# A change to a kernel

A Trainium2 kernel in raw Bass. Each change is traced through the code before it is run; then its result is given, and at the end why.

## The inputs

From the reference program:

~~~python
D_MODEL = 1024
BATCH = 1
SEQ = 256
DEPTH = 1
CHUNK = 64
NORM_EPS = 1e-5
SB_HEADS = 8
SB_HEAD_DIM = 64
SB_WIDTH = SB_HEADS * SB_HEAD_DIM
Q_BLOCK = 128
POOL_WINDOWS = (2, 4, 8, 16)
POOL_GROUPS = len(POOL_WINDOWS)
POOL_GROUP_DIM = 128
POOL_WIDTH = POOL_GROUPS * POOL_GROUP_DIM
MIX_WIDTH = SB_WIDTH + POOL_WIDTH
IN_PROJ_WIDTH = 3 * SB_WIDTH + POOL_WIDTH
N_EXPERTS = 32
TOP_K = 4
D_FF = D_MODEL
SWIGLU_LIMIT = 7.0
SWIGLU_ALPHA = 1.702
EXPERT_BLOCK = 256
kernel_name = "stickbreak_pool_hybrid_moe"
_drawn_inputs = setup_inputs
def setup_inputs(seed: int = 0) -> dict:
    key = jax.random.key(seed)
    ks = jax.random.split(key, 17)
    f32 = jnp.float32
    nrm = lambda k, shape, s: jax.random.normal(k, shape, f32) * s
    L = DEPTH
    return {
        "x": jax.random.normal(ks[0], (BATCH, SEQ, D_MODEL), f32),
        "norm1_g": 1.0 + nrm(ks[1], (L, D_MODEL), 0.02),
        "w_in": nrm(ks[2], (L, D_MODEL, IN_PROJ_WIDTH), D_MODEL ** -0.5),
        "sb_norm_g": 1.0 + nrm(ks[3], (L, SB_WIDTH), 0.02),
        "w_pool": nrm(ks[4], (L, POOL_GROUPS, POOL_GROUP_DIM, POOL_GROUP_DIM), POOL_GROUP_DIM ** -0.5),
        "pool_scale": 1.0 + nrm(ks[5], (L, POOL_GROUPS, POOL_GROUP_DIM), 0.02),
        "w_out": nrm(ks[6], (L, MIX_WIDTH, D_MODEL), MIX_WIDTH ** -0.5),
        "norm2_g": 1.0 + nrm(ks[7], (L, D_MODEL), 0.02),
        "w_router": nrm(ks[8], (L, D_MODEL, N_EXPERTS), D_MODEL ** -0.5),
        "b_router": nrm(ks[9], (L, N_EXPERTS), 0.01),
        "w_gate_up": nrm(ks[10], (L, N_EXPERTS, D_MODEL, 2 * D_FF), D_MODEL ** -0.5),
        "b_gate_up": nrm(ks[11], (L, N_EXPERTS, 2 * D_FF), 0.02),
        "w_down": nrm(ks[12], (L, N_EXPERTS, D_FF, D_MODEL), D_FF ** -0.5),
        "b_down": nrm(ks[13], (L, N_EXPERTS, D_MODEL), 0.02),
        "final_norm_g": 1.0 + nrm(ks[14], (D_MODEL,), 0.02),
    }
def setup_inputs(seed=0):
    import zlib
    import numpy as np
    out = dict(_drawn_inputs(seed))
    spreads = {}
    factors = {'b_router': 2.869, 'b_gate_up': 6.653, 'b_down': 7.547, 'final_norm_g': 2.869}
    for name, (base, spread) in spreads.items():
        noise = np.random.default_rng([zlib.crc32(name.encode()), seed]).standard_normal(out[name].shape)
        drawn = base * np.exp(spread * noise) if base else spread * noise
        out[name] = __import__('jax').numpy.asarray(drawn.astype(out[name].dtype))
    for name, factor in factors.items():
        out[name] = (out[name] * factor).astype(out[name].dtype)
    return out
~~~

## The kernel

This version passes the check below. Parts that the changes do not touch are left out, as marked.

~~~python
from contextlib import ExitStack
import concourse.bass as bass
from concourse import mybir
F32 = mybir.dt.float32
I32 = mybir.dt.int32
BF16 = mybir.dt.bfloat16
ALU = mybir.AluOpType
ACT = mybir.ActivationFunctionType
AX_X = mybir.AxisListType.X
P = 128
EPS = 1e-5
TOP_K = 4
# ... lines 13 to 15 left out
SLOTS = 64
SENTINEL = 2.0e38
TAKEN = 3.0e38
def build(nc, x, norm1_g, w_in, sb_norm_g, w_pool, pool_scale, w_out, norm2_g, w_router, b_router,
          w_gate_up, b_gate_up, w_down, b_down, final_norm_g, out):
    _, S, D = x.shape
# ... lines 22 to 25 left out
    _, NG, GC, _ = w_pool.shape
    HD = 64
    TT = S // P
    KD = D // P
# ... lines 30 to 32 left out
    assert (S, D, F, NIN, NE, SBW, NG, GC) == (256, 1024, 1024, 2048, 32, 512, 4, 128)
    CHUNK = 2048
    RING = 16
    UP_CHUNKS = KD
    DOWN_CHUNKS = KF // 2
    PER_EXPERT = UP_CHUNKS + DOWN_CHUNKS
    BODY = 4
    PAIRS = 5
    FIRST = 2 + 2 * PAIRS
    NLOOP = (NE - FIRST) // BODY
    PER_PAIR, PER_BODY = 2 * PER_EXPERT, BODY * PER_EXPERT
    EXTRA = 6
    PLACES = RING + EXTRA
    FRONT, LATE = [12, 13, 14, 15, 0, 1], [RING + 4, RING + 5]
    BACK = [*range(2, 8), *range(RING, RING + 4), *range(8, 12)]
    ONCE, SIXTH, ONCE_PLACE = 7, 6, PLACES
    FIRST_PLACES = FRONT + [RING + 5, ONCE_PLACE] + BACK + LATE
    SHARED, LAST = 5, 11
    PAIR_PLACES = (FRONT + BACK + LATE)[0::2] + [(FRONT + BACK)[2 * SHARED]]
    ROUND_OF = (0, 1, 2, 3, 8, 9, 4, LAST)
    ROUND = [PAIR_PLACES[p] for p in ROUND_OF]
    QUAD = 4
    assert len(FIRST_PLACES) == PER_PAIR and sorted(ROUND) == list(range(0, RING, 2))
    assert PER_BODY % RING == 0 and UP_CHUNKS == 8 and DOWN_CHUNKS == 4 and (NE - FIRST) % BODY == 0
# ... lines 57 to 63 stand in the diff
    SINGLE_LOAD = 0
    FIRST_PAIR = [(r, c) for r in range(2) for c in range(UP_CHUNKS)]
    FIRST_PAIR += [(r, UP_CHUNKS + c) for r in range(2) for c in range(DOWN_CHUNKS)]
    def first_signals(pair, chunks=PER_PAIR):
        return sum(FIRST_PLACES[n] // 2 == pair for n in range(chunks)
                   if n not in (SIXTH, ONCE) and (n in SINGLE or n % 2 == 0))
    def pair_sem(p):
        return PAIR_PLACES[p & ~1 if p % 6 < UP_CHUNKS // 2 else p] // 2
    def pair_signal(p):
# ... lines 73 to 90 stand in the diff
        slot = slot_of(m)
        c = m % PER_EXPERT
        if c < UP_CHUNKS:
            return slot // QUAD * 2 if c % QUAD == 0 else None
        return slot // 2
    def ring_signals(pair):
# ... lines 97 to 103 stand in the diff
        "wgu": w_gate_up.rearrange("l e d f -> (l e d) f"),
        "wd": w_down.rearrange("l e f d -> (l e f) d"),
        "bgu": b_gate_up.rearrange("l e (r c) -> (l e) r c", c=HALF),
    }
    with ExitStack() as ctx:
# ... lines 109 to 112 left out
        ring = sb("ring", [P, RING * CHUNK])
        w_qk = ring[:, 0:4 * CHUNK].rearrange("p (k n) -> p k n", k=KD)
        w_v = ring[:, 4 * CHUNK:6 * CHUNK].rearrange("p (k n) -> p k n", k=KD)
        w_u = ring[:, 6 * CHUNK:8 * CHUNK].rearrange("p (k n) -> p k n", k=KD)
        w_o = ring[:, 8 * CHUNK:12 * CHUNK].rearrange("p (k n) -> p k n", k=KD)
# ... lines 118 to 126 left out
        scat_one = [late[:, 3584 + S * r:3584 + S * (r + 1)] for r in range(2)]
        area = sb("area", [P, 10240])
        def part(lo, n, a=None):
            v = area[:, lo:lo + n]
            return v if a is None else v.rearrange("p (a b) -> p a b", a=a)
        hT = part(0, KD * S, KD)
        mixT = [xn[:, 1, S * j:S * (j + 1)] for j in range(4)] + [part(S * j, S) for j in range(4)]
        qkT = part(2048, 2048, 8)
        vtok = part(4096, TT * SBW, TT)
        uT = part(5120, NG * (S + 16), NG)
        lw = [part(6208 + 768 * i, 768, 2) for i in range(2)]
        aw = [part(7744 + 768 * i, 768, 2) for i in range(2)]
        win = [part(9280 + 272 * i, 272) for i in range(2)]
        sq = part(9824, S)
        h2T = part(0, KD * S, KD)
        xT = part(0, 1024, KD)
# ... lines 143 to 149 stand in the diff
            c = HALF * (r ^ half)
            return wide[half * SLOTS:(half + 1) * SLOTS, c:c + HALF]
# ... lines 152 to 162 left out
        roots = bias[:, 0:S]
        spread = [bias[:, S + tt * P:S + (tt + 1) * P] for tt in range(TT)]
        row_of, sel = sb("row_of", [P, 2]), sb("sel", [P, P])
        vecs = sb("vecs", [16, P])
        vecT = sb("vecT", [P, 24])
        ident = sb("ident", [P, P])
        masks = sb("masks", [P, 4 * P])
        negtri, negones, before, headmean = [masks[:, P * i:P * (i + 1)] for i in range(4)]
# ... lines 171 to 178 left out
        gateT, bdown, fg = xT[:, 0:2, :], wrouter[:].rearrange("p k e -> p (k e)"), vecs[0:8, :]
        many = [part(0, 4 * S, 4), masks[:].rearrange("p (a b) -> p a b", a=2),
                small.rearrange("p (a b) -> p a b", a=2)]
        iota = sb("iota", [P, S])
# ... lines 183 to 190 left out
        bank = [acc[:, b // 2, (b % 2) * HALF:(b % 2 + 1) * HALF] for b in range(4)]
        bank += [ctx.enter_context(nc.psum_tensor(f"bank{i}", [P, HALF], F32)) for i in range(4, 8)]
        G1, SBG, PSC = vecT[:, 0:8], vecT[:, 8:12], vecT[:, 12:16]
        G2 = vecT[:, 16:24]
        def d_step(src, k):
            return src[:, k * P:(k + 1) * P]
        def by_steps(cols):
            return cols.rearrange("p (q s) -> p s q", s=QUAD)
# ... lines 199 to 203 left out
        vecs_in = [sem(f"vecs_in{i}") for i in range(4)]
# ... lines 205 to 209 left out
        chunk_in = [sem(f"chunk_in{i}") for i in range(PLACES // 2)]
        pickr_ok, diag_ok, lg_s = map(sem, ("pickr_ok", "diag_ok", "lg_s"))
        bias_in = sem("bias_in")
        chunks_used = sem("chunks_used")
# ... lines 214 to 217 left out
        vec_t, vec_c, g1_c = sem("vec_t"), sem("vec_c"), sem("g1_c")
        warm = sem("warm")
        ssq, rtd, rinv, spread_ok, roots_ok, roots_c = map(
            sem, ("ssq", "rtd", "rinv", "spread_ok", "roots_ok", "roots_c"))
# ... lines 222 to 283 left out
        def _(sp):
# ... lines 285 to 289 left out
            for w, col, done in ((w_v, 2 * SBW, wv_in), (w_u, 3 * SBW, wu_in)):
                for c in range(2):
                    sp.dma_start(w[:, 4 * c:4 * c + 4, :],
                                 w_in[0, c * HALF:(c + 1) * HALF, col:col + SBW].rearrange(
                                     "(k p) n -> p k n", p=P)).then_inc(done, 16)
# ... lines 295 to 299 left out
            def load_two(e, c, s, done=None):
                src = rows_of(e, c, 2)
                dst = pair_place(s).rearrange("p (s f) -> p s f", s=src.shape[1])
                sp.dma_start(dst, src).then_inc(chunk_in[s // 2 if done is None else done], 16)
            def load_one(e, c, s, done=None):
                src = rows_of(e, c, 1)
                dst = place(s).rearrange("p (s f) -> p s f", s=src.shape[1])
                sp.dma_start(dst, src).then_inc(chunk_in[s // 2] if done is None else done, 16)
# ... lines 308 to 310 left out
            def free_first(n):
                s = slot_of(n, "first")
                if 0 <= s < 4:
                    sp.wait_ge(qk_ok, 1)
                elif s == 4:
                    sp.wait_ge(v_ok, 1)
                elif s == 6:
                    sp.wait_ge(u_ok, 2)
                elif s == RING:
# ... lines 320 to 322 left out
                elif s == RING + 2:
                    sp.wait_ge(ms_ok, NPAIR)
                elif s in (8, 10):
                    sp.wait_ge(wo_half, 1 + (s - 8) // 2)
                elif s == 11:
                    sp.wait_ge(wo_ok, 4)
                elif s == RING + 4:
# ... lines 330 to 337 stand in the diff
                    free_first(n)
                    load_two(*chunk(n), slot_of(n, "first"))
                load_once(0)
                for n in (20, 21, 22):
                    free_first(n)
                    load_one(*chunk(n), slot_of(n, "first"))
                sp.wait_ge(lg_ok, 2)
                load_once(1)
                for h in range(2):
                    sp.wait_ge(chunks_used, h + 1)
                    load_one(2, h, PAIR_PLACES[0] + h)
                for p in range(1, LAST):
                    sp.wait_ge(chunks_used, 1 + max(n for n in range(PER_PAIR)
                                                    if FIRST_PLACES[n] // 2 == PAIR_PLACES[p] // 2))
                    load_pair(2, p)
# ... lines 353 to 380 stand in the diff
                load_pair(e, LAST)
                for j in (4, 5):
                    sp.wait_ge(chunks_used, e * PER_EXPERT + 2 * ROUND_OF[j] + 2)
# ... lines 384 to 399 stand in the diff
            with sp.Fori(0, NLOOP - 2) as i:
                for r in range(BODY):
# ... lines 402 to 415 stand in the diff
                else:
                    for n in range(2):
                        sp.wait_ge(chunks_used, base + m + n + 1 - RING)
                        src = rows_of(NE - 1, c + n, 1)
                        dst = place(slot_of(m) + n).rearrange("p (s f) -> p s f", s=src.shape[1])
                        sp.dma_start(dst, src).then_inc(
                            last_in[(m - LAST_SINGLE) // 2] if n else chunk_in[slot_of(m) // 2], 16)
# ... lines 423 to 428 left out
        def _(pool):
            g = nc.gpsimd
            g.memset(ident[:], 0.0).then_inc(pool_c, 1)
# ... lines 432 to 434 left out
            g.affine_select(ident[:], ident[:], compare_op=ALU.not_equal, fill=1.0, base=0,
                            pattern=[[-1, P]], channel_multiplier=1).then_inc(consts, 1)
            g.affine_select(negtri[:], negtri[:], compare_op=ALU.is_ge, fill=0.0, base=0,
                            pattern=[[-1, P]], channel_multiplier=1).then_inc(consts, 1)
            g.affine_select(before[:], before[:], compare_op=ALU.is_gt, fill=0.0, base=0,
                            pattern=[[1, P]], channel_multiplier=-1).then_inc(consts, 1)
            g.iota(iota[:], pattern=[[1, S]], base=0, channel_multiplier=0,
                   allow_small_or_imprecise_dtypes=True).then_inc(iota_f, 1)
            g.iota(row_of[:], pattern=[[-32, 2]], base=0, channel_multiplier=1,
                   allow_small_or_imprecise_dtypes=True).then_inc(row_c, 1)
            for tt in range(TT):
                g.iota(gtab[:, tt, :, 2], pattern=[[0, NE // 2 + 1]], base=tt * P,
# ... lines 447 to 453 left out
            for gr in range(NG):
                pool.wait_ge(u_c, gr // 2 + 1)
                src = uT[:, gr, :]
                for lev in range(gr + 1):
# ... lines 458 to 463 left out
                    g.tensor_tensor(dst[:, 16:16 + S], src[:, 16:16 + S], src[:, 16 - w:16 - w + S],
# ... lines 465 to 468 left out
        def _(act):
            a = nc.scalar
            for i, (src, lo, n) in enumerate(((norm1_g, 0, 8), (sb_norm_g, 8, 4),
# ... lines 472 to 478 stand in the diff
            for tt in range(TT):
                act.wait_ge(tr, 2 * tt + 2)
                for k in range(4):
                    a.activation(hT[:, 4 + k, tt * P:(tt + 1) * P],
                                 bank[5 + 2 * tt][:, k * P:(k + 1) * P], ACT.Copy,
                                 scale=G1[:, 4 + k:5 + k]).then_inc(tr_a, 1)
# ... lines 485 to 490 left out
            act.dma_start(wpool[:], w_pool[0].rearrange("g c d -> c g d")).then_inc(wpool_in, 16)
            act.dma_start(wrouter[:].rearrange("p (c s) e -> p c s e", s=4), w_router[0].rearrange(
# ... lines 493 to 498 stand in the diff
                    cols = slice(hf * HALF, (hf + 1) * HALF)
                    a.activation(step_cols(tt, hf * HALF, HALF), by_steps(xn[:, tt, cols]), ACT.Copy).then_inc(ssq, 1)
# ... lines 501 to 520 left out
            def square_out(j):
                act.wait_ge(o_c, j + 1)
                if j >= 1:
# ... lines 524 to 529 stand in the diff
                                 ACT.Copy, scale=PSC[:, g:g + 1]).then_inc(poolT_ok, 1)
            def head_root(j):
                act.wait_ge(ms_ok, j + 1)
                lo = 0 if j >= 2 else S
                a.activation(head_rms(j), bank[4 + j % 2][:, lo:lo + S], ACT.Sqrt,
# ... lines 535 to 602 left out
            def rows_out(used, r):
                act.wait_ge(chunks_used, used)
                lo = (r % 2) * SLOTS
                a.activation(ypair[lo:lo + SLOTS, 0:HALF], BY[0:SLOTS, :], ACT.Copy).then_inc(y_lo, 1)
            def fast_expert(e, r, gains=False):
                fast_sigmoid(e)
                if gains:
                    last_gains()
                fast_hidden(e)
                rows_out((e + 1) * PER_EXPERT, r)
            with act.If(crowded):
# ... lines 614 to 627 left out
                act.wait_ge(chunk_in[(RING + 4) // 2], 16)
# ... lines 629 to 636 left out
            with act.Else():
# ... lines 638 to 655 left out
                act.wait_ge(chunks_used, NE * PER_EXPERT - DOWN_CHUNKS)
                a.activation(ylast(0, 0), BY[0:SLOTS, :], ACT.Copy).then_inc(y30, 1)
                act.wait_ge(chunks_used, NE * PER_EXPERT)
# ... lines 659 to 674 left out
        def _(dve):
# ... lines 676 to 700 left out
            dve.wait_ge(row_c, 1)
            v.tensor_scalar(row_of[64:P, :], row_of[64:P, :], -64.0, None, ALU.add).then_inc(row_c, 1)
# ... lines 703 to 709 stand in the diff
                v.tensor_tensor(
                    hT[:, k:k + n, tt * P:(tt + 1) * P],
                    bank[4 + 2 * tt][:, k * P:(k + n) * P].rearrange("p (k t) -> p k t", k=n),
                    G1[:, k:k + n].unsqueeze(2).to_broadcast([P, n, P]), ALU.mult).then_inc(g1_c, 1)
# ... lines 714 to 716 left out
            for tt in range(TT):
                dve.wait_ge(rtd, tt + 1)
                v.reciprocal(stat[:, 2 + tt:3 + tt], stat[:, 2 + tt:3 + tt]).then_inc(rinv, 1)
# ... lines 720 to 729 stand in the diff
            for b in range(2):
                v.scalar_tensor_tensor(out=qkT[:, 2 * b:2 * b + 2, :],
# ... lines 732 to 738 left out
            def frames_out(b):
                dve.wait_ge(u_ok, b + 1)
                v.tensor_tensor(uT[:, 2 * b:2 * b + 2, 16:16 + S],
# ... lines 742 to 763 left out
            def heads_out(j):
                dve.wait_ge(o_ok, j + 1)
                v.tensor_copy(mixT[j], bank[4 + j % 2][:, 0:S]).then_inc(o_c, 1)
            def pool_mix(g):
# ... lines 768 to 770 left out
                dve.wait_ge(win_out, g + 1)
                v.scalar_tensor_tensor(out=uT[:, g, 16:16 + S], in0=w[:, 16:16 + S],
# ... lines 773 to 778 stand in the diff
            dve.wait_ge(consts, 5)
            v.tensor_copy(before_b[:], before[:]).then_inc(wrouter_c, 1)
            v.reduce_sum(stack[:], ident[:].rearrange("p (a e) -> p e a", a=4), AX_X).then_inc(
# ... lines 782 to 896 left out
            def gathered(q, kh, ready, done, src=BM):
                dve.wait_ge(ready, q + 1)
                v.tensor_tensor(xT[:, 4 * kh:4 * kh + 4, :],
                                src[:].rearrange("p (k t) -> p k t", k=4),
                                G2[:, 4 * kh:4 * kh + 4].unsqueeze(2).to_broadcast([P, 4, P]),
                                ALU.mult).then_inc(done, 1)
# ... lines 903 to 914 left out
            def gathered_first(k, n, src, ready, nth, done):
                dve.wait_ge(ready, nth)
                lo = k % 4 * P
                v.tensor_tensor(xT[:, k:k + n, :],
                                src[:, lo:lo + n * P].rearrange("p (k t) -> p k t", k=n),
                                G2[:, k:k + n].unsqueeze(2).to_broadcast([P, n, P]),
                                ALU.mult).then_inc(done, 1)
# ... lines 922 to 940 left out
            def gate_rows():
                dve.wait_ge(gT_ok, 1)
                v.tensor_copy(gateT, bank[3][:, 0:S].rearrange("p (a b) -> p a b", a=TT)).then_inc(gT_c, 1)
# ... lines 944 to 965 left out
            def rows_out(e, r, used=None):
                dve.wait_ge(chunks_used, (e + 1) * PER_EXPERT if used is None else used)
# ... lines 968 to 1001 left out
            def last_pair():
# ... lines 1003 to 1007 left out
                dve.wait_ge(chunks_used, used + DOWN_CHUNKS)
                v.tensor_copy(ylast(0, 1), BY[SLOTS:P, :]).then_inc(y30, 1)
                dve.wait_ge(chunks_used, used + 2 * DOWN_CHUNKS)
                v.tensor_copy(ylast(1, 1), BM[SLOTS:P, :]).then_inc(y31, 1)
            def first_pair():
# ... lines 1013 to 1019 left out
                dve.wait_ge(chunks_used, UP_CHUNKS + 2)
# ... lines 1021 to 1044 left out
            with dve.If(crowded):
# ... lines 1046 to 1080 left out
                for tt in range(TT):
                    v.tensor_copy(acc[:, tt, :].rearrange("p (c q s) -> p c s q", c=2, s=QUAD),
                                  xres[:, tt, :].rearrange("p (c s q) -> p c s q", c=2, s=QUAD)).then_inc(
                        sum_ok, 1)
            with dve.Else():
# ... lines 1086 to 1090 left out
                with dve.Fori(0, NE // 2 - 3) as i:
# ... lines 1092 to 1108 left out
        def _(pe):
# ... lines 1110 to 1114 left out
                    mm(bank[3][:], ones[:], ones[:].unsqueeze(1).to_broadcast([P, 4, P]), start=True)
            pe.wait_ge(ones_c, 1)
# ... lines 1117 to 1130 stand in the diff
                        m = t.transpose(bank[4 + 2 * tt + kh][:, k * P:(k + 1) * P],
                                        d_step(src[:, tt, :], 4 * kh + k), ident[:])
                    m.then_inc(tr, 1)
            def spread_roots():
                pe.wait_ge(spread_ok, 2)
# ... lines 1136 to 1153 stand in the diff
                    m = mm(bank[c // 2][:, (c % 2) * S:(c % 2 + 1) * S],
                           w_qk[:, k, c * P:(c + 1) * P], hT[:, k, :],
                           start=(k == 0 and c % 2 == 0), stop=(k == KD - 1 and c % 2 == 1))
            m.then_inc(qk_ok, 1)
            def project_v(steps):
                for k in steps:
                    if k == 0:
                        pe.wait_ge(vec_c, 2)
# ... lines 1162 to 1168 left out
            def project_u(b, steps=range(KD)):
                for k in steps:
                    if b == 0 and k == 0:
                        pe.wait_ge(wu_in, 32)
                    for c in (2 * b, 2 * b + 1):
                        m = mm(bank[6 + b][:, (c % 2) * S:(c % 2 + 1) * S],
# ... lines 1175 to 1178 left out
            def scores(j):
# ... lines 1180 to 1184 left out
                for h in range(2):
                    mm(zb[h][:, 0:S], kk[h][:, 0:P], q[h], start=True)
                for h in range(2):
                    m = mm(zb[h][:, S:S + P], kk[h][:, P:S], q[h][:, P:S])
                m.then_inc(z_ok, 1)
            def after_sums(j):
                pe.wait_ge(l_ok, 2 * j + 2)
                for h in range(2):
                    zb = bank[2 * (j % 2) + h]
                    lt = lw[j % 2][:, h, :]
                    mm(zb[:, 0:S], negtri[:], lt[:, 0:S])
                    mm(zb[:, P:S], negones[:], lt[:, S:S + P])
                    m = mm(zb[:, S:S + P], negtri[:], lt[:, S:S + P], stop=True)
# ... lines 1198 to 1335 left out
            def gather(q, kh, free, done):
                pe.wait_ge(pickr_ok, q + 1)
                if free is not None:
# ... lines 1339 to 1344 left out
                m.then_inc(done, 1)
            def gather_first(lo, n, dst, done, used=0):
                for k in range(lo, lo + n):
                    for tt in range(TT):
# ... lines 1349 to 1351 left out
                        if used and k == lo and tt == 0:
                            m.then_inc(chunks_used, used)
                m.then_inc(done, 1)
# ... lines 1355 to 1366 left out
            def chunk_wait(i, m, stage):
                slot = slot_of(m, stage)
                if stage == "first" and m == SIXTH:
# ... lines 1370 to 1400 stand in the diff
                if wait_x2:
                    pe.wait_ge(pre_ok, 4)
# ... lines 1403 to 1411 left out
            def up_step(i, n, stage, k, cols, banks=(BG, BU)):
                slot = chunk_wait(i, n, stage)
                for gu, b in enumerate(banks):
                    for hf in range(2):
                        m = mm(b[hf * SLOTS:(hf + 1) * SLOTS, :], xT[:, k, cols],
                               up_w(slot, gu, hf), stop=(k == KD - 1))
                return m
            pe.wait_ge(x0_ok, 1)
            for k in range(EARLY):
                up_step(0, k, "first", k, slice(0, SLOTS))
            def turn_gates():
                pe.wait_ge(gate_ok, 2)
                for tt in range(TT):
                    for r in range(4):
                        m = mm(bank[3][32 * r:32 * (r + 1), tt * P:(tt + 1) * P], gate[:, tt, :], ident[:],
# ... lines 1427 to 1430 left out
            def turn_hidden(e):
                pe.wait_ge(h_ok, e + 1)
                for j in range(4):
                    m = t.transpose(BG[:, j * P:(j + 1) * P], upc[:, j::4], ident[:])
                m.then_inc(hT_ok, 1)
            def first_pair():
                first = [slice(0, SLOTS), slice(SLOTS, 2 * SLOTS)]
                gather_first(2, 2, bank[1], ga_ok, EARLY)
                pe.wait_ge(x0_ok, 2)
                for k in range(EARLY, KD):
# ... lines 1441 to 1449 left out
                    up_step(0, k, "first", k, first[0]).then_inc(chunks_used, 1)
# ... lines 1451 to 1453 left out
                for k in range(KD):
# ... lines 1455 to 1463 left out
                    up_step(0, UP_CHUNKS + k, "first", k, first[1], bank[0:2]).then_inc(chunks_used, 1)
                pe.wait_ge(hT_c, 1)
                for c in range(DOWN_CHUNKS):
                    if c == 2:
                        turn_hidden(1)
                    down_step(c, chunk_wait(0, 2 * UP_CHUNKS + c, "first"))
# ... lines 1470 to 1476 left out
                for c in range(DOWN_CHUNKS):
                    if c == 2:
                        gather(1, 1, xa_ok, gb_ok)
                    down_step(c, chunk_wait(0, 2 * UP_CHUNKS + DOWN_CHUNKS + c, "first"), hid1)
            def down_step(c, slot, src=hidT, dst=BY):
# ... lines 1482 to 1488 left out
                m.then_inc(chunks_used, 1)
# ... lines 1490 to 1513 left out
            def last_pair():
                e = NE - 2
                def up(r):
                    for k in range(KD):
                        slot = last_slot(r, k)
                        for gu, b in ((0, BG), (1, BU)):
                            for hf in range(2):
                                m = mm(b[hf * SLOTS:(hf + 1) * SLOTS, :],
                                       xT[:, k, r * SLOTS:(r + 1) * SLOTS], up_w(slot, gu, hf),
                                       stop=(k == KD - 1))
                        m.then_inc(chunks_used, 1)
# ... lines 1525 to 1529 left out
                up(0)
# ... lines 1531 to 1536 left out
                up(1)
                for c in range(DOWN_CHUNKS):
                    if c == 2:
                        turn_hidden(e + 1)
                    down_step(c, last_slot(0, UP_CHUNKS + c))
                pe.wait_ge(info_c, NE // 2)
                pe.wait_ge(hT_c, e + 2)
                for c in range(DOWN_CHUNKS):
                    if c == 2:
                        combine_one(0, (0,))
                    down_step(c, last_slot(1, UP_CHUNKS + c), hid31, BM)
                combine_one(0, (1,))
                combine_one(1)
            def fast_expert(i, r, q, stage, last=False):
# ... lines 1551 to 1557 stand in the diff
                if halves:
                    pe.wait_ge(xa_ok, q + 1)
                elif r % 2 == 0:
                    pe.wait_ge(xb_ok, q + 1)
                for k in range(KD):
                    if halves and k == 4:
                        pe.wait_ge(xb_ok, q + 1)
                    up_step(i, m0 + k, stage, k, cols).then_inc(chunks_used, 1)
                if r % 2 == 0:
                    combine(q - 1, halves)
                else:
                    gather(q + 1, 0, info_c, ga_ok)
                if last and r % 2:
                    pe.wait_ge(y_lo, e)
                    pe.wait_ge(y_hi, e)
                    pe.wait_ge(uc_ok, e + 1)
                    final_gain()
                turn_hidden(e)
                if r % 2 == 0:
                    pe.wait_ge(pick_ok, q + 2)
                    if last:
                        info_of_each(q + 1)
                    else:
                        slot_info(q + 1)
                else:
                    gather(q + 1, 1, xa_ok, gb_ok)
                pe.wait_ge(hT_c, e + 1)
                for c in range(DOWN_CHUNKS):
# ... lines 1586 to 1597 stand in the diff
                last_pair()
            with pe.Else():
# ... lines 1600 to 1608 left out
                                   stop=(k == 3))
                        m.then_inc(tr, 1)
# ... lines 1611 to 1617 stand in the diff
                            n = FIRST_PAIR.index((r, c))
                            if n == ONCE:
                                pe.wait_ge(swap_in, 16)
                                return RING + 4
                            slot = chunk_wait(i, n, stage)
                            if n == 22:
                                pe.wait_ge(swap_in, 32)
                            return slot
                        return last_slot(r - 2, c) if last else chunk_wait(i, m0 + c, stage)
                    used = (0, UP_CHUNKS)[r] if stage == "first" else PER_EXPERT
                    pe.wait_ge(sel_ok, e + 1)
                    for tt in range(TT):
                        for b in range(4):
# ... lines 1631 to 1634 left out
                            if used and tt == 0 and b == 0:
                                m.then_inc(chunks_used, used)
                        for k in range(KD):
                            slot = at(k)
                            for b in range(4):
                                m = mm(bank[b][:], many[max(0, k // 2 - 1)][:, k if k < 4 else k % 2,
                                                                            tt * P:(tt + 1) * P],
                                       up_w(slot, b // 2, b % 2), stop=(k == KD - 1))
                        m.then_inc(n_up, 1)
                        for hf in range(2):
# ... lines 1645 to 1648 left out
                            for j in range(4):
                                m = t.transpose(BG[:, j * P:(j + 1) * P], upc[:, j::4], ident[:])
# ... lines 1651 to 1653 left out
                        for f in range(KF):
                            slot = at(UP_CHUNKS + f // 2)
                            for hf in range(2):
                                m = mm(bank[5 + hf][:], hidT_all[:, f, :], down_w(slot, f % 2, hf),
                                       start=(f == 0), stop=(f == KF - 1))
                                if stage == "first" and r == 1 and tt == 1 and f == 0 and hf == 0:
                                    m.then_inc(chunks_used, PER_EXPERT - UP_CHUNKS)
# ... lines 1661 to 1674 stand in the diff
        "b_router", "w_gate_up", "b_gate_up", "w_down", "b_down", "final_norm_g"]
def kernel(**inputs):
# ... lines 1677 to 1692 left out
~~~

## The check

Each version is built for the chip and then run in the instruction-level simulator with its race detector on. The run must end, and the outputs must be finite and agree with the reference within bounds. A version can fail by a data race, a semaphore race, a deadlock, NaN or inf, wrong values, a read of memory that it has not written, or a refusal by the build. The simulator fills memory that was never written with NaN and refuses most reads of bytes that still belong to an earlier tile.

## Change 1, to the kernel above

~~~diff
--- before.py
+++ after.py
@@ -57,7 +57,7 @@
     def slot_of(n, stage="ring"):
         if stage == "first":
             return FIRST_PLACES[n]
-        if stage == "pair":
+        if stage in ("second", "pair"):
             return PAIR_PLACES[n // 2] + n % 2
         return ROUND[n // 2 % len(ROUND)] + n % 2
     SINGLE = range(20, 24)
@@ -73,18 +73,24 @@
         return None if p % 6 < UP_CHUNKS // 2 and p % 2 else pair_sem(p)
     def pair_signals(pair, loads=LAST + 1):
         return sum(pair_signal(p) == pair for p in range(loads))
+    def second_signals(pair, loads=LAST + 1):
+        return (sum(PAIR_PLACES[p] // 2 == pair for p in range(loads))
+                + (PAIR_PLACES[SINGLE_LOAD] // 2 == pair))
     def finer_signals(pair):
-        return (sum(pair_sem(p) == pair for p in range(LAST) if pair_signal(p) is None)
-                + (pair_sem(SINGLE_LOAD) == pair))
+        return sum(pair_sem(p) == pair for p in range(LAST) if pair_signal(p) is None)
     def signals(pair):
-        return (first_signals(pair) + PAIRS * pair_signals(pair) + finer_signals(pair)
-                + (ROUND[6] // 2 == pair))
+        return (first_signals(pair) + second_signals(pair) + finer_signals(pair)
+                + (PAIRS - 1) * pair_signals(pair) + sum(ROUND[j] // 2 == pair for j in (0, 2, 6)))
     def loads_of(n, stage):
         if stage == "first":
             return first_signals(slot_of(n, stage) // 2, (n | 1) + 1)
         if stage == "pair":
             pair = pair_sem(n // 2)
-            return first_signals(pair) + finer_signals(pair) + pair_signals(pair, n // 2 + 1)
+            return (first_signals(pair) + second_signals(pair) + finer_signals(pair)
+                    + pair_signals(pair, n // 2 + 1))
+        if stage == "second":
+            pair = PAIR_PLACES[n // 2] // 2
+            return first_signals(pair) + second_signals(pair, n // 2 + 1)
         pair = ring_pair(n)
         return signals(pair) + sum(ring_signal(m) == pair for m in range(0, n + 1, 2))
     def ring_signal(m):
@@ -97,7 +103,9 @@
         return sum(ring_signal(m) == pair for m in range(0, PER_BODY, 2))
     def ring_pair(m):
         return slot_of(m) // QUAD * 2 if m % PER_EXPERT < UP_CHUNKS else slot_of(m) // 2
-    LAST_LOADS = [(0, c, 24 + c) for c in (0, QUAD)] + [(1, 0, 32), (1, QUAD, None)]
+    LAST_FINE = PER_EXPERT
+    LAST_LOADS = [(0, c, 24 + c) for c in range(0, 8, 2)]
+    LAST_LOADS += [(1, c, 32 + c if c < 4 else None) for c in range(0, 8, 2)]
     LAST_LOADS += [(r, 8 + c, 36 + 4 * r + c) for r in range(2) for c in (0, 2)]
     LAST_SINGLE = 40
     rows = {
@@ -143,7 +151,6 @@
         gatec, upc = [part(1024 + HALF * i, HALF) for i in range(2)]
         hid1 = xT[:, 4:8, :]
         diag = [gatec[:, tt * P:(tt + 1) * P] for tt in range(TT)]
-        g2rows = part(7744, 4 * P)[0:2, :]
         wide = sb("wide", [P, D])
         ypair = wide[:]
         def ylast(r, half):
@@ -330,8 +337,8 @@
                     sp.wait_ge(ssq, 10)
             def chunk(n):
                 return FIRST_PAIR[n]
-            def load_pair(e, p):
-                load_two(e + p // 6, p % 6 * 2, PAIR_PLACES[p], pair_sem(p))
+            def load_pair(e, p, done=None):
+                load_two(e + p // 6, p % 6 * 2, PAIR_PLACES[p], done)
             def first_loads():
                 load_one(*chunk(SIXTH), RING + 5, six_in)
                 for n in (0, 2, 4, *range(8, 20, 2)):
@@ -353,28 +360,28 @@
                     if p == 2:
                         sp.wait_ge(chunks_used, SIXTH + 1)
                         load_one(*chunk(23), RING + 5)
-            def pair_loads(e):
+            def pair_loads(e, finer=False):
                 for p in range(LAST + 1):
-                    if p % 6 < UP_CHUNKS // 2 and p % 2 == 0:
+                    up = p % 6 < UP_CHUNKS // 2
+                    if up and p % 2 == 0 and not finer:
                         continue
                     sp.wait_ge(chunks_used, e * PER_EXPERT + (2 * p + 2))
                     if p == SHARED:
                         load_pair(e, LAST)
                     elif p == LAST:
                         load_pair(e + 2, SHARED)
-                    elif pair_signal(p) is None:
+                    elif up and not finer:
                         load_four(e + 2 + p // 6, p % 6 * 2 - 2, PAIR_PLACES[p - 1])
-                    elif p % 6 >= UP_CHUNKS // 2:
-                        load_pair(e + 2, p)
+                    else:
+                        load_pair(e + 2, p, pair_sem(p))
             def load_four(e, c, s):
                 dst = quad_place(s).rearrange("p (s f) -> p s f", s=QUAD)
                 sp.dma_start(dst, rows_of(e, c, QUAD)).then_inc(chunk_in[s // 2], 16)
             def ring_loads():
                 e = FIRST - 2
-                sp.wait_ge(chunks_used, e * PER_EXPERT + 4)
-                load_four(FIRST, 0, ROUND[0])
-                sp.wait_ge(chunks_used, e * PER_EXPERT + 8)
-                load_four(FIRST, QUAD, ROUND[2])
+                for j in range(4):
+                    sp.wait_ge(chunks_used, e * PER_EXPERT + 2 * j + 2)
+                    load_two(FIRST, 2 * j, ROUND[j], ROUND[j & ~1] // 2)
                 sp.wait_ge(chunks_used, e * PER_EXPERT + 10)
                 load_two(FIRST + 1, 0, ROUND[6])
                 sp.wait_ge(chunks_used, e * PER_EXPERT + 2 * SHARED + 2)
@@ -384,16 +391,21 @@
                     load_two(FIRST, 2 * j, ROUND[j])
                 sp.wait_ge(chunks_used, e * PER_EXPERT + PER_PAIR)
                 load_two(FIRST + 1, 2, ROUND[7], ROUND[6] // 2)
-            def load_expert(e, m0, begun=0):
-                for c in range(begun, UP_CHUNKS, QUAD):
+            def load_expert(e, m0, begun=0, finer=False):
+                for c in range(begun, UP_CHUNKS, 2 if finer else QUAD):
+                    if finer:
+                        sp.wait_ge(chunks_used, e * PER_EXPERT + (c + 2) - RING)
+                        load_two(e, c, slot_of(m0 + c))
+                        continue
                     sp.wait_ge(chunks_used, e * PER_EXPERT + (c + QUAD) - RING)
                     load_four(e, c, slot_of(m0 + c))
                 for c in range(UP_CHUNKS, PER_EXPERT, 2):
                     sp.wait_ge(chunks_used, e * PER_EXPERT + (c + 2) - RING)
                     load_two(e, c, slot_of(m0 + c))
             first_loads()
-            with sp.Fori(0, PAIRS - 1) as i:
-                pair_loads(i * 2 + 2)
+            pair_loads(2, True)
+            with sp.Fori(0, PAIRS - 2) as i:
+                pair_loads(i * 2 + 4)
             ring_loads()
             for r in range(1, BODY):
                 load_expert(FIRST + r, r * PER_EXPERT, max(0, RING - PER_EXPERT) if r == 1 else 0)
@@ -402,14 +414,11 @@
                     load_expert(i * BODY + (FIRST + BODY + r), r * PER_EXPERT)
             base = NE - BODY
             for r in range(2):
-                load_expert(base + r, r * PER_EXPERT)
+                load_expert(base + r, r * PER_EXPERT, 0, r * PER_EXPERT >= LAST_FINE)
             base *= PER_EXPERT
             for r, c, m in LAST_LOADS:
                 if m is None:
-                    load_four(base // PER_EXPERT + 2 + r, c, RING)
-                elif c < UP_CHUNKS:
-                    sp.wait_ge(chunks_used, base + m + QUAD - RING)
-                    load_four(base // PER_EXPERT + 2 + r, c, slot_of(m))
+                    load_two(base // PER_EXPERT + 2 + r, c, RING + c - QUAD)
                 elif m < LAST_SINGLE:
                     sp.wait_ge(chunks_used, base + m + 2 - RING)
                     load_two(base // PER_EXPERT + 2 + r, c, slot_of(m))
@@ -472,7 +481,6 @@
                                               (pool_scale, 12, 4))):
                 v = src[0, :, :] if len(src.shape) == 3 else src.rearrange("l (r c) -> (l r) c", c=P)
                 act.dma_start(vecs[lo:lo + n, :], v).then_inc(vecs_in[i], 16)
-            act.dma_start(g2rows, norm2_g.rearrange("l (r c) -> (l r) c", c=4 * P)).then_inc(vecs_in[3], 16)
             act.wait_ge(edge_c, 3)
             a.activation(stat[:, 15:16], epsc[:], ACT.Sqrt).then_inc(warm, 1)
             act.wait_ge(vec_c, 1)
@@ -493,6 +501,9 @@
                 "(c p s) e -> p c s e", p=P, s=4)).then_inc(
                 wrouter_in, 16)
             act.dma_start(brow[:], b_router.broadcast_to([P, NE])).then_inc(brow_in, 16)
+            act.dma_start(G2.rearrange("p (c s) -> p c s", s=QUAD), norm2_g[0].rearrange(
+                "(c p s) -> p c s", p=P, s=QUAD)).then_inc(vecs_in[3], 16)
+            act.wait_ge(vec_t, 2)
             act.dma_start(fg, final_norm_g.rearrange("(r c) -> r c", c=P)).then_inc(fg_in, 16)
             for tt in range(TT):
                 for hf in range(2):
@@ -524,6 +535,7 @@
                     act.wait_ge(ms_ok, j)
                 a.activation(sq[:], mixT[j], ACT.Square).then_inc(sq_ok, 1)
             def pooled_out(b):
+                act.wait_ge(vec_c, 2)
                 act.wait_ge(pool_ok, b + 1)
                 for g in (2 * b, 2 * b + 1):
                     a.activation(mixT[4 + g], bank[6 + b][:, (g % 2) * S:(g % 2 + 1) * S],
@@ -703,7 +715,7 @@
             dve.wait_ge(row_c, 2)
             choose_bias(0)
             dve.wait_ge(vec_t, 1)
-            v.tensor_copy(vecT[:, 0:16], bank[0][:, 0:16]).then_inc(vec_c, 1)
+            v.tensor_copy(G1, bank[0][:, 0:8]).then_inc(vec_c, 1)
             dve.wait_ge(vec_c, 1)
             def first_half(tt, k, n):
                 dve.wait_ge(tr, 2 * tt + 1)
@@ -720,10 +732,9 @@
                 dve.wait_ge(rinv, tt + 1)
                 v.tensor_scalar(spread[tt], ident[:], stat[:, 2 + tt:3 + tt], -1.0, ALU.mult,
                                 ALU.mult).then_inc(spread_ok, 1)
-            dve.wait_ge(vec_t, 2)
-            v.tensor_copy(G2, bank[4][:, 0:8]).then_inc(vec_c, 1)
             dve.wait_ge(roots_ok, 1)
             v.tensor_copy(roots, bank[6][:, 0:S]).then_inc(roots_c, 1)
+            v.tensor_copy(vecT[:, 8:16], bank[6][:, S + 8:S + 16]).then_inc(vec_c, 1)
             dve.wait_ge(roots_c, 1)
             roots2 = roots.unsqueeze(1).to_broadcast([P, 2, S])
             dve.wait_ge(qk_ok, 1)
@@ -773,6 +784,7 @@
                                        scalar=1.0 / WINDOWS[g], in1=uT[:, g, 16:16 + S],
                                        op0=ALU.mult, op1=ALU.subtract).then_inc(mix_ok, 1)
             dve.wait_ge(vec_c, 2)
+            dve.wait_ge(vecs_in[3], 16)
             dve.wait_ge(wrouter_in, 16)
             v.tensor_tensor(wrouter[:], wrouter[:], G2.unsqueeze(2).to_broadcast([P, KD, NE]),
                             ALU.mult).then_inc(wrouter_c, 1)
@@ -1117,14 +1129,9 @@
             keep_warm(8)
             pe.wait_ge(consts, 5)
             def turn_vecs():
-                for i in range(3):
-                    pe.wait_ge(vecs_in[i], 16)
-                t.transpose(bank[0][:, 0:16], vecs[:], ident[0:16, 0:16]).then_inc(vec_t, 1)
-            def turn_g2():
-                pe.wait_ge(vecs_in[3], 16)
-                for s in range(4):
-                    m = t.transpose(bank[4][:, s:8:4], g2rows[:, s::4], ident[0:2, 0:2])
-                m.then_inc(vec_t, 1)
+                pe.wait_ge(vecs_in[1], 16)
+                pe.wait_ge(vecs_in[2], 16)
+                t.transpose(bank[6][:, S:S + 16], vecs[:], ident[0:16, 0:16]).then_inc(vec_t, 1)
             def turn(src, tt, halves=(0, 1)):
                 for kh in halves:
                     for k in range(4):
@@ -1136,18 +1143,18 @@
                 for tt in range(TT):
                     m = mm(bank[6][:, tt * P:(tt + 1) * P], negones[:], spread[tt], start=True, stop=True)
                 m.then_inc(roots_ok, 1)
+            pe.wait_ge(vecs_in[0], 16)
+            t.transpose(bank[0][:, 0:8], vecs[0:8, :], ident[0:8, 0:8]).then_inc(vec_t, 1)
             for tt in range(TT):
                 pe.wait_ge(x_in[tt], 16)
                 turn(xn, tt)
-                if tt == 0:
-                    turn_vecs()
             for k in range(KD):
                 if k < 4 and k % 2 == 0:
                     pe.wait_ge(g1_c, 2 + k // 2)
                 if k == 4:
-                    turn_g2()
                     pe.wait_ge(tr_a, 8)
                 if k == 6:
+                    turn_vecs()
                     spread_roots()
                 pe.wait_ge(wqk_in[k], 16)
                 for c in range(8):
@@ -1370,31 +1377,34 @@
                     pe.wait_ge(six_in, 16)
                 elif stage == "first" and m == ONCE:
                     pe.wait_ge(once_in, 32)
-                elif stage == "first":
+                elif stage in ("first", "second"):
                     pe.wait_ge(chunk_in[slot // 2], 16 * loads_of(m, stage))
                 elif stage == "pair":
                     pair = pair_sem(m // 2)
                     pe.wait_ge(chunk_in[pair], i * (16 * pair_signals(pair)) + 16 * loads_of(m, stage))
+                elif stage == "end":
+                    pair = ring_pair(m) if m < LAST_FINE else slot // 2
+                    pe.wait_ge(chunk_in[pair], 16 * last_signals(pair, m))
                 else:
                     pair = ring_pair(m)
                     pe.wait_ge(chunk_in[pair], i * (16 * ring_signals(pair)) + 16 * loads_of(m, stage))
                 return slot
             ring_at = {(r, c + n): m if m is None else m + n for r, c, m in LAST_LOADS
-                       for n in range(QUAD if c < UP_CHUNKS else 2)}
+                       for n in range(2)}
             def last_signals(pair, m):
-                sent = [ring_pair(n) for n in range(0, 24, 2) if ring_signal(n) is not None]
+                sent = [ring_signal(n) if n < LAST_FINE else slot_of(n) // 2 for n in range(0, min(m + 1, 24), 2)]
                 sent += [slot_of(n) // 2 for r, c, n in LAST_LOADS if n is not None and n <= m]
                 return signals(pair) + (NLOOP - 1) * ring_signals(pair) + sent.count(pair)
             def last_slot(r, c):
                 m = ring_at[r, c]
                 if m is None:
-                    pair = RING // 2
+                    pair = (RING + c - QUAD) // 2
                     pe.wait_ge(chunk_in[pair], 16 * (signals(pair) + 1))
                     return RING + c - QUAD
                 if m > LAST_SINGLE and m % 2:
                     pe.wait_ge(last_in[(m - LAST_SINGLE) // 2], 16)
                     return slot_of(m)
-                pair = slot_of(m) // 2 if c >= UP_CHUNKS else slot_of(m) // QUAD * 2
+                pair = slot_of(m) // 2
                 pe.wait_ge(chunk_in[pair], 16 * last_signals(pair, m))
                 return slot_of(m)
             def combine(q, wait_x2=False):
@@ -1551,7 +1561,7 @@
                 e = q * 2 + r % 2
                 m0 = r * PER_EXPERT
                 cols = slice((r % 2) * SLOTS, (r % 2 + 1) * SLOTS)
-                halves = stage == "pair" and r == 0
+                halves = stage in ("second", "pair") and r == 0
                 pe.wait_ge(sel_ok, e + 1)
                 add_bias(BG, 0)
                 add_bias(BU, 64)
@@ -1586,12 +1596,14 @@
                     down_step(c, chunk_wait(i, m0 + UP_CHUNKS + c, stage))
             def fast_body(i, experts=BODY, last=False):
                 for r in range(experts):
-                    fast_expert(i, r, i * 2 + (FIRST // 2 + r // 2), "ring", last)
+                    fast_expert(i, r, i * 2 + (FIRST // 2 + r // 2), "end" if last else "ring", last)
             with pe.If(roomy):
                 first_pair()
-                with pe.Fori(0, PAIRS) as i:
+                for r in range(2):
+                    fast_expert(0, r, 1, "second")
+                with pe.Fori(0, PAIRS - 1) as i:
                     for r in range(2):
-                        fast_expert(i, r, i + 1, "pair")
+                        fast_expert(i, r, i + 2, "pair")
                 with pe.Fori(0, NLOOP - 1) as i:
                     fast_body(i)
                 fast_body(NLOOP - 1, 2, True)
@@ -1611,7 +1623,7 @@
                 pe.wait_ge(n_acc, 4)
                 pe.wait_ge(tr_c, 10)
                 def all_tokens(i, r, stage, last=False):
-                    e = {"first": r, "pair": i * 2 + (2 + r), "ring": i * BODY + (FIRST + r)}[stage]
+                    e = {"first": r, "second": 2 + r, "pair": i * 2 + (4 + r)}.get(stage, i * BODY + (FIRST + r))
                     m0 = r * PER_EXPERT
                     def at(c):
                         if stage == "first":
@@ -1661,14 +1673,16 @@
                         m.then_inc(n_y, 1)
                 for r in range(2):
                     all_tokens(0, r, "first")
-                with pe.Fori(0, PAIRS) as i:
+                for r in range(2):
+                    all_tokens(0, r, "second")
+                with pe.Fori(0, PAIRS - 1) as i:
                     for r in range(2):
                         all_tokens(i, r, "pair")
                 with pe.Fori(0, NLOOP - 1) as i:
                     for r in range(BODY):
                         all_tokens(i, r, "ring")
                 for r in range(BODY):
-                    all_tokens(NLOOP - 1, r, "ring", r >= 2)
+                    all_tokens(NLOOP - 1, r, "end", r >= 2)
                 pe.wait_ge(n_acc, 4 * NE + 4)
                 final_gain()
 _INS = ["x", "norm1_g", "w_in", "sb_norm_g", "w_pool", "pool_scale", "w_out", "norm2_g", "w_router",
~~~

### Trace

1. Hunks in order.
- `slot_of` gains "second", mapped through PAIR_PLACES.
- `second_signals`, `finer_signals`, `signals` and `loads_of` are recounted for `chunk_in`.
- `LAST_LOADS` is split into twos; `LAST_FINE` = 12.
- `g2rows` goes.
- `load_pair` gets `done`; `pair_loads` and `load_expert` get `finer`; `ring_loads` uses twos; the pair Fori starts at expert 4.
- ACT loads G2 by DMA, waits `vec_t` 2 before `fg`, and waits `vec_c` 2 in `pooled_out`.
- DVE copies G1 from bank 0, and vecT 8:16 from bank 6 after `roots`; it waits `vecs_in[3]`.
- PE transposes 8 rows early; `turn_vecs` moves to k == 6 in bank 6.
- PE `chunk_wait`, `fast_expert` and `all_tokens` take "second" and "end"; `last_signals` and `last_slot` are recounted.

2. Tables. PAIR_PLACES = 12,14,0,2,4,6,16,18,8,10,20,6. ROUND = 12,14,0,2,8,10,4,6. `pair_sem` for p = 0..11: 6,6,0,0,2,3,8,8,4,4,10,3. `pair_signal` is None for p = 1,3,7,9. First-stage signals are 1 on every semaphore except 5 and 10, which have 2.

3. Second stage, experts 2 and 3. The two `load_one(2, h, PAIR_PLACES[0] + h)` raise semaphore 6 twice. `load_pair(2, p)` for p = 1..10 with `done=None` raises 7,0,1,2,3,8,9,4,5,10. p = 11 comes from `load_pair(e, LAST)` on 3. `second_signals` gives 2 on 6, 2 on 3 and 1 elsewhere, which agrees. At n = 0 PE waits 16*(1+2) = 48 on semaphore 6; the next load there waits `chunks_used` 26, so it cannot fill in.

4. First pair round, `pair_loads(2, True)`, loads experts 4 and 5. Semaphore 6 gets p0 and p1: total 1+2+2 = 5. `loads_of(0,"pair")` = 1+2+1+1 = 5. Semaphore 3 for p5: 1+2+0+1 = 4, and the arrivals are n12, second p5, second p11, pair p5. Semaphore 2: 3 against 3. Slot reuse: p0 waits 26, after chunks 24 and 25 leave slots 12 and 13; p11 of expert 3 waits 36, after expert 2's last two leave slot 6.

5. Middle and last rounds. `sp.Fori(0, PAIRS - 2)` gives e = 4,6,8, loading 6/7, 8/9, 10/11 in fours. PE's Fori runs 4 trips, experts 4 to 11. At i = 1 semaphore 6 wants 6; the fifth was reached in round one and the four adds one. Expert 11's p11 is loaded by `load_pair(e, LAST)` in `ring_loads`.

6. Ring prologue. j = 0..3 load slots 12,14 on semaphore 6 and 0,2 on 0, at counts 122,124,126,128, each after that pair of expert 10 is consumed. `signals` adds one for ROUND[0], ROUND[2] and ROUND[6] (6, 0, 2). Before the ring, `signals` without that term gives 8 on 6 (1+2+1+4); actual arrivals are 1+2+2+3 = 8. Semaphore 0: 1+1+1+4 = 7 against 1+1+2+3 = 7. Semaphore 3: 1+2+8 = 11 against 3+4+4 = 11.

7. Can the load at 122 on semaphore 6 overlap PE's p1 wait there? Yes, but that wait's value was already observed at p0, so no later increment is needed to meet it. Likewise m = 16 after m = 0 in the final body.

8. Final body, base 336. Expert 28 keeps fours: signals 6,0,4,5. Expert 29 `finer`: m = 12,14,16,18 to slots 4,6,12,14, semaphores 2,3,6,7; then 20,22 on 0,1. `last_signals` counts m < 12 by `ring_signal` and the rest by `slot_of(n)//2`. m = 16 wants two on 6 (m0, m16); m = 14 one on 3; m = 20 two on 0. Waits are 336+m+2-16, which frees the chunk 16 earlier.

9. Last pair: m = 24..34 go to slots 8,10,4,6,12,14. m = 28 wants two on 2 (m12, m28); m = 36 three on 0 (m4, m20, m36); m = 40 three on 4. Chunks 4..7 of expert 31 go to places 16 and 18: semaphore 8 wants 7+1, semaphore 9 wants 2+1, one `load_two` each. Places 16..19 were last read by expert 11, long before the preceding SP waits.

10. Could the crowded path block, since it raises `chunks_used` by 12 only at an expert's start? Expert 4 needs p5, released at 48, raised by its first matmul. Expert 30's loads up to m = 38 need 360, raised at its start; m = 40 needs 361, met by 372 at expert 31. The dictionary gives e = 2+r for "second", 4+2i+r for "pair" and 28+r for "end". No block.

11. G2: `"(c p s) -> p c s"` puts norm2[512c+4p+s] in column 4c+s; the removed transposes wrote column s+4r with norm2[512r+4p+s]. Same values, and the DMA targets SBUF. DVE waits `vecs_in[3]` 16 before its wrouter read; the printed `gathered` reads follow. DMA writes cols 16:24 only, disjoint from DVE's copies.

12. Vectors: PE waits `vecs_in[0]` and transposes rows 0:8 to bank 0, read by DVE before `g1_c`, which PE awaits at k = 0 before writing bank 0. `turn_vecs` waits 1 and 2. `fg` overwrites vecs 0:8 only after `vec_t` 2.

13. Is bank 6 free at `turn_vecs`, which now precedes the `spread_ok` wait? It held the tt = 1 turn for `first_half`. PE has waited `g1_c` 2 at k = 0 and 3 at k = 2. The calls are left out; those values suit (0,0,4),(1,0,2),(1,2,2), so 3 covers all bank 6 reads. ACT reads banks 5 and 7. `spread_roots` with `start=True` clears has_written bits, not data, as the Trainium skill's PSUM page states, so cols 256:272 survive. `roots_ok`, later on the same PE, orders DVE's copy.

14. Deadlock at ACT's `vec_t` 2? PE reaches `turn_vecs` needing `g1_c` and `tr_a` 8, both produced before that wait, and `wqk_in`. `rtd` is needed only afterwards, in `spread_roots`. No printed cycle. `vec_c` 2 comes from DVE after `roots_ok`; `project_v` waits for it once the qk loop has issued, which also clears bank 6 for `project_u` if v goes first (calls left out). PSC on ACT is covered by the new `vec_c` 2 wait; the SBG reader is left out.

15. Every printed count balances. The riskiest new access is the transpose into bank 6, closed by `pe.wait_ge(g1_c, 2 + k // 2)` at k = 2, with the unseen call list as residual doubt. The forecast is a pass.

Verdict before the run: it passes the check (chance of passing: 83 in 100).

### Result

The version passed the check. It also gave the right result on a Trainium2 chip.

## Why change 1 passed

A near version failed with a data race:

~~~text
PsumBankConflict: PSUM bank conflict (core 0): DVE READ(bank6) and the earlier PE WRITE(bank6) both use PSUM bank 6, partitions 0-31, and nothing orders them: the earlier instruction is PE instruction #76 and engine DVE is only synchronized with PE instructions through #74.
Prior Instruction I-1526 :  PE Matmult out=[dt.float32@bank6_set+128:[[512, 128], [1, 128]]] in=[dt.float32@bias_set+384:[[512, 128], [1, 128]], dt.float32@masks_set+128:[[512, 128], [1, 128]]] start_tensor_calc=True stop_tensor_calc=True tile_size=(128, 128) tile_position=(0, 0)  update:S[roots_ok]++1
[cut]
~~~

From that version to this one:

~~~diff
--- before.py
+++ after.py
@@ -733,8 +733,7 @@
                 v.tensor_scalar(spread[tt], ident[:], stat[:, 2 + tt:3 + tt], -1.0, ALU.mult,
                                 ALU.mult).then_inc(spread_ok, 1)
-            dve.wait_ge(vec_t, 2)
-            v.tensor_copy(vecT[:, 8:16], bank[6][:, S + 8:S + 16]).then_inc(vec_c, 1)
             dve.wait_ge(roots_ok, 1)
             v.tensor_copy(roots, bank[6][:, 0:S]).then_inc(roots_c, 1)
+            v.tensor_copy(vecT[:, 8:16], bank[6][:, S + 8:S + 16]).then_inc(vec_c, 1)
             dve.wait_ge(roots_c, 1)
             roots2 = roots.unsqueeze(1).to_broadcast([P, 2, S])
~~~

The place easiest to break is bank 6. The version's `turn_vecs` puts the transpose in `bank[6][:, S:S + 16]`, and `spread_roots` then writes `bank[6]` columns 0 to 255 in the same partitions. DVE copies columns 264 to 271 into `vecT[:, 8:16]` only behind `dve.wait_ge(roots_ok, 1)`. That increment sits on the last spread matmul. The Trainium skill's TensorE page says matmuls complete in program order, so both spread matmuls and the earlier transpose are finished.

The near version read the same columns after `dve.wait_ge(vec_t, 2)`. That proves the transpose complete, but not the spread matmuls behind it. The message names this conflict: DVE reads bank 6 knowing PE only through #74, while PE #76, the matmul with `update:S[roots_ok]++1`, writes it.

The columns are disjoint, so the deciding rule is not about bytes. The Trainium skill's PSUM page says two engines must not use one bank and 32-partition quadrant at once, and the message applies it to partitions 0-31. The same page says `first_mm` clears bits, not data, so the transposed columns survive the spread matmuls.

On the other side, `project_v` holds PE at `pe.wait_ge(vec_c, 2)`, raised by this copy. Its place before the next bank 6 write depends on calls left out.

The trace in hindsight. The forecast was right. Step 13 decided it: "`roots_ok`, later on the same PE, orders DVE's copy". It treated that as order for the data and never asked whether DVE's read could meet the spread matmuls in the same bank. Step 15 named the earlier `g1_c` hand-over as riskiest instead. One premise in step 10 is too broad: the crowded path raises `chunks_used` by 12 at an expert's start only from expert 2 on, while the first pair raises it by `UP_CHUNKS` (8) at expert 1's start and by `PER_EXPERT - UP_CHUNKS` (4) inside expert 1; the cases that step 10 checks all lie later, so its conclusion stands. The `chunk_in` totals recount: 5 on semaphore 6 and 4 on 3 in the first pair round, 8, 7 and 11 before the ring, 7+1 and 2+1 for places 16 to 19. The `first_half` calls in step 13 and the order of projections in step 14 were inferred from left-out lines; the pass and the chip run settle those doubts for this version as run.

To carry over. When a small result moves into a PSUM bank that another engine goes on writing, check that the reader waits for the last of those writes in that bank and quadrant that is not itself held until after the read, and not only for the write that produced its own columns.
